# A change to a kernel

A Trainium2 kernel in raw Bass. Each change is traced through the code before it is run; then its result is given, and at the end why.

## The inputs

From the reference program:

~~~python
D_MODEL = 1024
BATCH = 1
SEQ = 512
DEPTH = 2
HEAD_DIM = 64
ROPE_THETA = 10000.0
EPS = 1e-6
NEG_INF = -1e30
Q_BLOCK = 128
MLA_HEADS = 8
MLA_Q_RANK = 256
MLA_KV_RANK = 128
MLA_NOPE_DIM = 64
MLA_ROPE_DIM = 32
MLA_V_DIM = 64
DIL_PATTERNS = ((128, 1), (512, 4), (2048, 16))
DIL_HEADS_PER_GROUP = 4
DIL_HEADS = DIL_HEADS_PER_GROUP * len(DIL_PATTERNS)
BAND_BLOCK = 128
NA_HEADS = 8
NA_KH = 8
NA_KW = 16
GRID_W = 64
N_BRANCH = 3
D_FF = -(-(8 * D_MODEL) // (3 * 256)) * 256
A_COLS = MLA_Q_RANK + MLA_KV_RANK + MLA_ROPE_DIM
B_COLS = 3 * DIL_HEADS * HEAD_DIM
C_COLS = 3 * NA_HEADS * HEAD_DIM
G_COLS = N_BRANCH * D_MODEL
IN_COLS = A_COLS + B_COLS + C_COLS + G_COLS
IN_SPLITS = (MLA_Q_RANK, MLA_Q_RANK + MLA_KV_RANK, A_COLS, A_COLS + B_COLS, A_COLS + B_COLS + C_COLS)
A_OUT = MLA_HEADS * MLA_V_DIM
B_OUT = DIL_HEADS_PER_GROUP * HEAD_DIM
C_OUT = NA_HEADS * HEAD_DIM
N_MIXERS = 2
N_RET = (DEPTH + 1) // 2
N_LRU = DEPTH // 2
RET_HEADS = D_MODEL // 256
def setup_inputs(seed=0):
    out = dict(first_inputs(seed))
    for name, value in second_inputs(seed + 1).items():
        if name != "x":
            out[name + "_2"] = value
    return out
def setup_inputs(seed=0):
    import zlib
    import numpy as np
    out = dict(_drawn_inputs(seed))
    spreads = {}
    factors = {'g_mix': 7.623, 'g_q': 8.0, 'g_kv': 8.0, 'lru_gate_b_2': 23.541, 'g_ffn': 3.283}
    for name, (base, spread) in spreads.items():
        noise = np.random.default_rng([zlib.crc32(name.encode()), seed]).standard_normal(out[name].shape)
        drawn = base * np.exp(spread * noise) if base else spread * noise
        out[name] = __import__('jax').numpy.asarray(drawn.astype(out[name].dtype))
    for name, factor in factors.items():
        out[name] = (out[name] * factor).astype(out[name].dtype)
    return out
~~~

## The kernel

This version passes the check below. Parts that the changes do not touch are left out, as marked.

~~~python
import concourse.bass as bass
from concourse import mybir
import numpy as np
from contextlib import ExitStack
F32 = mybir.dt.float32
F32R = mybir.dt.float32r
BF16 = mybir.dt.bfloat16
ALU = mybir.AluOpType
ACT = mybir.ActivationFunctionType
AX = mybir.AxisListType
NT = 8
S = 512
FF = 22
LW = 12
# ... lines 15 to 21 stand in the diff
A0, B0, C0, G0 = 0, 416, 2720, 4256
BPERM = list(range(0, 16)) + list(range(32, 48)) + list(range(16, 32)) + list(range(48, 64))
SWAP = list(range(16, 32)) + list(range(0, 16))
HALVES = ((slice(0, 64), slice(64, 128)), (slice(64, 128), slice(0, 64)))
BIG = 3e38
COLS = {}
def _col(name, n):
    COLS[name] = (sum(c for _, c in COLS.values()), n)
for _l in range(2):
    _col(f"g_mix{_l}", 8)
    _col(f"g_ffn{_l}", 8)
    _col(f"g_q{_l}", 2)
    _col(f"g_kv{_l}", 1)
_col("g_final", 8)
for _l in range(2):
    for _j in range(4):
        _col(f"norm{_l}{_j}", 8)
for _j in range(4):
    _col(f"conv{_j}", LW)
_col("conv_b", LW)
_col("gb_r", LW)
_col("gb_i", LW)
_col("a_param", LW)
NCOL = sum(c for _, c in COLS.values())
SEMS = (
    "mm", "st", "qk", "tp", "pv",
    "wh", "zh", "hi", "rr", "cp", "ex", "th",
    "wl", "zl", "lo", "sq", "ev", "mn", "rc", "xx", "rv",
    "pw", "sc", "pl",
    "rawf", "raw0", "raw1", "raw2", "raw3", "cst0", "cst", "idn", "tab", "rct", "kct", "msk", "cb0", "cb1", "dec", "ret", "out", "out2",
) + tuple(f"xi{i}" for i in range(8))
class Book:
    def __init__(self):
# ... lines 55 to 60 stand in the diff
    def needs(self, c):
        c = min(c, len(self.ring) - 1)
        after = self.s_next(c)
        return max([r[-1] for r in self.ring[max(0, c - 8):c + 1]] + ([after[-1]] if after else []))
class Dry:
    def matmul(self, *args, **kw):
        return self
    transpose = activation = tensor_tensor = tensor_scalar = scalar_tensor_tensor = tensor_copy = matmul
    memset = reciprocal = stream_shuffle = tensor_reduce = tensor_tensor_reduce = matmul
    bn_stats = bn_aggr = tensor_tensor_scan = dma_start = then_inc = matmul
class Line:
    def __init__(self, m, book, e=None, sems=None):
        self.m, self.book, self.e, self.sems = m, book, e or Dry(), sems
        self.passed, self.count, self.level, self.last = {}, {}, 0, None
    next, carried = 0, -1
    def weights(self, upto, least=-1):
        pass
    def wait_ge(self, sem, *event):
        key = (sem,) + event
        at = self.book.level.get(key, 0)
        least = max(self.carried, self.book.halved.get(key, -1))
        self.weights(at, least)
        self.carried = least
        self.level = max(self.level, at)
        if self.sems is not None:
            n = self.book.number[key]
            if self.passed.get(sem, 0) < n:
                self.e.wait_ge(self.sems[sem], n)
                self.passed[sem] = n
    def tell(self, sem, *event, by=1):
        self.count[sem] = n = self.count.get(sem, 0) + by
        for one in (event if isinstance(event[0], tuple) else (event,)):
            key = (sem,) + one
            assert self.sems is None or self.book.number[key] >= n, key
            self.book.number[key] = max(n, self.book.number.get(key, 0))
            self.book.level[key] = self.level
            self.book.halved[key] = max(self.carried, self.next - 1)
        self.last = (sem, n)
        return (self.sems[sem] if self.sems is not None else None), by
    def end(self, stage, eng):
        sem, n = self.last
        self.book.fence[stage, eng] = sem
        self.book.number[sem, "end", stage, eng] = n
        self.book.level[sem, "end", stage, eng] = self.level
    def after(self, stage, *engines):
        for eng in engines:
            if (stage, eng) in self.book.fence:
                self.wait_ge(self.book.fence[stage, eng], "end", stage, eng)
def b32(ap):
    return ap.bitcast(F32)
def part(ap, i, n=512):
# ... lines 112 to 120 left out
def ends(sizes, slots):
    out, left, g = [], 0, 0
    for n in slots:
        left += n
        out.append([])
        while g < len(sizes) and left >= sizes[g]:
            left -= sizes[g]
            out[-1].append(g)
# ... lines 129 to 131 left out
class Mem:
    def __init__(self, nc, ctx, A):
# ... lines 134 to 138 left out
        self.s_raw = [self.place("s_raw0", o, 1024 * RAWS)]
        self.raw = [self.s_raw[0][:, 1024 * i:1024 * i + 1024] for i in range(RAWS)]
# ... lines 141 to 143 left out
        self.wl = [self.place(f"wl{i}", o + 1024 * i, 1024, F32R) for i in range(RING)]
# ... lines 145 to 183 left out
    def block1(self):
# ... lines 185 to 197 left out
        self.m_p = [T(f"m_p{i}", o) for i, o in enumerate((52, 53, 54, 59))]
# ... lines 199 to 209 left out
        self.b_pt12 = [T(f"b_pt12{i}", o, .5) for i, o in enumerate((51, 51.5, 17, 17.5))]
        self.b_mask = T("b_mask", 52, 2.25, BF16)
        self.b_yt, self.b_yf = T("b_yt", 54.25), T("b_yf", 55.25)
        self.c_v = T("c_v", 22, 8, R)
        self.c_k = [[T(f"c_k{s}{i}", 30 + 2.5 * s + 1.25 * i, 1.25, R) for i in range(2)] for s in range(2)]
        self.c_kl = [T(f"c_kl{s}", o, 1.25, R) for s, o in enumerate((51.75, 53, -2))]
        self.c_q = [[T(f"c_q{s}{i}", o + i, 1, R) for i in range(2)] for s, o in enumerate((57.25, 35))]
        self.c_p = [T(f"c_p{i}", o, .5) for i, o in enumerate((37, 37.5, 38, 38.5, 51.25, 59.25))]
        self.c_pt = [(T("c_pth0", 39, 2, R), T("c_ptl0", 41, 2, R)), (T("c_pth1", 43, 2, R), T("c_ptl1", 45, 2, R))]
        self.c_nb = [T("c_nb0", 47, 1.5), T("c_nb1", 48.5, 1.5)]
        self.c_kf, self.c_qf = T("c_kf", 50, 1.25), T("c_qf", 56.25)
        self.mgh, self.mgl = T("f_mgh", 22, 8, R), T("f_mgl", 30, 8, R)
        self.g = [T("f_g0", 20), T("f_g1", 21)]
        self.mh = [T(f"f_mh{i}", i, 1, R) for i in range(FF)]
        self.ml = [T(f"f_ml{i}", 22 + i, 1, R) for i in range(FF)]
        self.f_t = [[T(f"f_t{s}{i}", 44 + 4 * s + i) for i in range(4)] for s in range(2)]
        self.sp = T("sp_tmp", 56)
        self.nh, self.nl = [T(f"n_h{i}", i, 1, R) for i in range(8)], [T(f"n_l{i}", 8 + i, 1, R) for i in range(8)]
        self.hh, self.hl = [T(f"h_h{i}", 16 + i, 1, R) for i in range(HALF)], [T(f"h_l{i}", 27 + i, 1, R) for i in range(HALF)]
        self.n_x = T("n_xa", 21, 4), T("n_xb", 32, 4)
        self.n_t = T("n_ta", 25, 2), T("n_tb", 36, 2)
        self.s_s = [[T(f"s_s{i}{j}", 38 + 1.5 * i + .5 * j, .5) for j in range(3)] for i in range(2)]
        self.s_b = T("s_b", 41, 2)
        self.s_raw.append(T("s_raw1", 52, 4))
        self.raw += [self.s_raw[1][:, 1024 * i:1024 * i + 1024] for i in range(2)]
        self.th, self.tl = [[z[:, 1024 * j:1024 * j + 1024] for j in range(4)] for z in (self.z1, self.z2)]
    def block2(self, z1, z2):
        T, R = self.T, F32R
        self.x2 = [T("x2", 59)] + self.x[:7]
        self.r_oh = [T(f"r_oh{h}", 4 * h, 4, R) for h in range(3)] + [z1[:, 0:2048]]
        self.r_ol = [T(f"r_ol{h}", 12 + 4 * h, 4, R) for h in range(3)] + [z2[:, 0:2048]]
        self.r_vh, self.r_vl = T("r_vh", 24, 4, R), T("r_vl", 28, 4, R)
        self.r_sh, self.r_sl = T("r_sh", 32, 2.5, R), T("r_sl", 34.5, 2.5, R)
        self.r_q = [(T(f"r_qh{i}", 37 + i, 1, R), T(f"r_ql{i}", 39 + i, 1, R)) for i in range(2)]
        self.r_k = [(T(f"r_kh{i}", 41 + i, 1, R), T(f"r_kl{i}", 43 + i, 1, R)) for i in range(2)]
        self.r_g, self.r_d = T("r_g", 45, 4), T("r_d", 49)
        self.r_co, self.r_si = T("r_co", 50), T("r_si", 51)
        self.r_t = [T(f"r_t{i}", 52 + i) for i in range(4)]
        self.r_r1 = T("r_r1", 58)
        self.r_on = [T("r_on0", 56), T("r_on1", 57), self.r_r1, self.sqa]
        self.mb = [T(f"mb{i}", 44 + i) for i in range(8)]
        self.u_us = [(T(f"u_ush{i}", 26.25 + 2 * i, 1, R), T(f"u_usl{i}", 27.25 + 2 * i, 1, R)) for i in range(4)]
        self.u_hy = [(T(f"u_hyh{i}", i, 1, R), T(f"u_hyl{i}", 10 + i, 1, R)) for i in range(10)] + self.u_us[0:2]
        self.u_pad = [T(f"u_pad{i}", 20 + 1.0625 * i, 1.0625) for i in range(2)]
        self.u_uc = [T(f"u_uc{i}", 22.25 + i) for i in range(4)]
        self.u_g = [[T(f"u_g{s}{i}", 34.25 + 2 * s + i) for i in range(2)] for s in range(4)]
        self.u_t = [[T(f"u_t{s}{i}", 42.25 + 3 * s + i) for i in range(3)] for s in range(2)]
        self.u_y = [T(f"u_y{i}", 48.25 + i) for i in range(4)]
        self.u_q = [T(f"u_q{i}", 52.25 + i) for i in range(2)]
        self.u_h = [T(f"u_h{i}", 54.25 + i) for i in range(2)]
class Pe(Line):
    def __init__(self, *args):
        super().__init__(*args)
# ... lines 263 to 274 stand in the diff
        self.slots, self.slot, self.first = n, self.slot % n, first
        for slot in range(n, 4):
            self.held.pop(slot, None)
    def mm(self, out, l, r, start, stop, inside=False):
        return self.e.matmul(out, l, r, start=start, stop=stop, skip_group_check=inside)
    def tr(self, out, in_):
        return self.e.transpose(out, in_, self.m.ident)
    def claim(self, b, sem, *event):
        if b in self.tenant:
            self.wait_ge(*self.tenant[b])
        self.tenant[b] = (sem,) + event
        return self.m.bank[b]
    def take(self, descs):
        n = len(descs)
        if self.pos + n > 8:
            self.skip()
            self.chunk += 1
            self.level, self.next = self.chunk, self.chunk + 1
            self.pos = 0
            self.book.ring.append(("p", self.load()))
        a = slice(self.pos * 128, (self.pos + n) * 128)
        c, s = self.chunk, self.chunk % RING
        key = (c,) if c else (c, self.pos // 4)
        self.pos += n
        self.book.plan[-1] += descs
        return c, self.m.wh[s][:, a], self.m.wl[s][:, a], key
    def skip(self):
        if self.chunk >= 0:
            self.book.plan[-1] += [None] * (8 - self.pos)
        self.pos = 8
# ... lines 305 to 311 stand in the diff
        self.level, self.next, self.pos = self.chunk, self.chunk + 1, 8
        self.book.ring.append(("s", part, unit, *loads))
        c, s = self.chunk, self.chunk % RING
        return c, self.m.wh[s], self.m.wl[s], (c,)
    def product(self, w, side, x, k0, out, fresh, *event):
        for k in range(4):
            cs = slice(512 * side + 128 * k, 512 * side + 128 * k + 128)
            xh, xl = x(k0 + k)
            self.wait_ge("wh", *w[3])
            self.mm(out, w[1][:, cs], xh, fresh and k == 0, False, True)
            self.mm(out, w[1][:, cs], xl, False, False, True)
            self.wait_ge("wl", *w[3])
            t = self.mm(out, w[2][:, cs], xh, False, k == 3, True)
        t.then_inc(*self.tell("mm", event, *self.spent(w)))
    def spent(self, w):
        n = self.turn[w[0]] = self.turn.get(w[0], 0) + 1
        return [("w", w[0])] if self.book.turns.get(w[0]) == n else []
    def tile(self, n, k, K, x, desc, b, free):
        w = self.take([desc(n, k)])
        out = self.claim(b, *free) if k == 0 else self.m.bank[b]
        xh = x[0](k)
        self.wait_ge("wh", *w[3])
        self.mm(out, w[1], xh, k == 0, False)
        self.mm(out, w[1], x[1](k), False, False)
        self.wait_ge("wl", *w[3])
        t = self.mm(out, w[2], xh, False, k == K - 1)
        said = self.spent(w) + ([("acc",) + n] if k == K - 1 else [])
        if said:
            t.then_inc(*self.tell("mm", *said))
    def group(self, tiles, K, x, desc, banks, frees, extra={}, ks=None):
        for k in ks or range(K):
            for n, b, free in zip(tiles, banks, frees):
                self.tile(n, k, K, x, desc, b, free)
            if k in extra:
                extra[k]()
    def steps(self, n, K, x, desc, b, free):
        for k in range(K):
            self.tile(n, k, K, x, desc, b, free)
            yield
    def turned(self, keys, nt, K, x, desc, banks, frees, extra={}, width=None):
        width = width or 128 * nt
        for k in range(K):
            w = self.take([desc(j, k) for j in range(nt)])
            for t in range(4):
                out = (self.claim(banks[t], *frees[t]) if k == 0 else self.m.bank[banks[t]])[:, 0:width]
                xh = x[0](k, t)
                self.wait_ge("wh", *w[3])
                self.mm(out, xh, w[1][:, 0:width], k == 0, False)
                self.mm(out, x[1](k, t), w[1][:, 0:width], False, False)
                self.wait_ge("wl", *w[3])
# ... lines 362 to 367 left out
    def halves(self, tiles, K, x, desc, banks, frees, extra={}, one_bank=True):
# ... lines 369 to 371 left out
        for h in range(2):
            c = slice(256 * h, 256 * h + 256)
            for k in range(K):
                for i, n in enumerate(tiles):
                    if h == 0:
                        kept.append(self.take([desc(n, k)]))
# ... lines 378 to 387 left out
                    self.wait_ge("wl", *w[3])
# ... lines 389 to 424 left out
    def sums(self, ps, at, src, start):
        for r in range(4):
            first = start and r == 0
            i = self.mm(ps[:, at + r:at + r + 1], part(src, r, 128), self.m.ones, first, first or r == 3, not first)
# ... lines 429 to 447 left out
def pieces(c):
    if c:
        return [((c,), None, slice(0, 1024))]
    return [((0, 0), "rawf", slice(0, 512)), ((0, 1), "raw0", slice(512, 1024))]
def landed(L, n):
    slot = L.book.loads[n][0]
    L.wait_ge(*(("raw0", 0, 1) if n == 0 else (f"raw{slot}", n)))
def raw_of(m, book, n):
    return m.raw[book.loads[n][0]]
class Splitter(Line):
    def __init__(self, *args):
        super().__init__(*args)
        self.next, self.lead, self.inside = 0, 0, False
    def weights(self, upto, least=-1):
        while not self.inside and self.next <= min(max(upto + self.lead, least), self.book.chunks - 1):
            self.inside = True
            self.split(self.next)
            self.next += 1
            self.inside = False
    def ahead(self):
        self.weights(self.level + 2 - self.lead)
    def ahead_of(self, level):
        self.weights(level + 2 - self.lead)
    def reach(self, mark, n):
        self.weights(self.book.mark[mark] + n - self.lead)
class Act(Splitter):
    def cp(self, out, in_, scale=1.0):
        return self.e.activation(out, in_, ACT.Copy, scale=scale)
    def fn(self, out, in_, func, **kw):
        return self.e.activation(out, in_, func, **kw)
    def split(self, c):
        if c >= RING:
            self.wait_ge("mm", "w", c - RING)
        if self.book.ring[c][0] == "s":
            self.high_s(c, *self.book.ring[c][1:])
            return
        for piece in pieces(c) if c else pieces(c)[0:1]:
            self.high(c, *piece)
    def high(self, c, key, sem, cut):
        m, n = self.m, self.book.ring[c][1]
        if sem:
            self.wait_ge(sem, *key)
        else:
            landed(self, n)
        self.cp(m.wh[c % RING][:, cut], raw_of(m, self.book, n)[:, cut]).then_inc(*self.tell("wh", *key))
    def high_s(self, c, part, unit, a, b):
        m, wh = self.m, self.m.wh[c % RING]
        src = m.s_raw[self.book.loads[a][0] // 2]
        if part == 0:
# ... lines 497 to 503 stand in the diff
            self.cp(wh, m.s_b).then_inc(*self.tell("wh", c))
        else:
            landed(self, b)
            self.cp(wh[:, 0:512], src[:, 1536:2048]).then_inc(*self.tell("wh", c))
class Dve(Splitter):
    lag = 0
    def weights(self, upto, least=-1):
        super().weights(upto, least - self.lag)
    def tt(self, out, a, b, op):
        return self.e.tensor_tensor(out, a, b, op)
    def ts(self, out, a, s1, s2, op0, op1):
        return self.e.tensor_scalar(out, a, s1, s2, op0, op1)
    def stt(self, out, a, s, b, op0, op1):
        return self.e.scalar_tensor_tensor(out, a, s, b, op0, op1)
    def lo(self, out, src, hi):
        return self.e.tensor_tensor(out, src, b32(hi), ALU.subtract)
    def lo_scaled(self, out, src, scale, hi):
        return self.e.scalar_tensor_tensor(out, src, scale, b32(hi), ALU.mult, ALU.subtract)
    def min_sum(self, out, s, add, init, acc):
        return self.e.tensor_tensor_reduce(out, s, add, 1.0, init, ALU.add, ALU.min, acc)
    def split(self, c):
        after = self.book.s_next(c)
        if after:
            self.sums(*after[2:])
        if self.book.ring[c][0] == "s":
            self.low_s(c, *self.book.ring[c][1:])
            return
        for piece in pieces(c) if c else pieces(c)[0:1]:
            self.low(c, *piece)
    def low(self, c, key, sem, cut):
        m, n = self.m, self.book.ring[c][1]
        self.wait_ge("wh", *key)
        said = (key, ("rel", n)) if sem != "rawf" else (key,)
        self.lo(m.wl[c % RING][:, cut], raw_of(m, self.book, n)[:, cut], m.wh[c % RING][:, cut]).then_inc(*self.tell("wl", *said))
    free_b = None
    def sums(self, unit, a, b):
        m = self.m
        src = m.s_raw[self.book.loads[a][0] // 2]
        landed(self, a)
        landed(self, b)
        if self.free_b:
            self.wait_ge("wl", *self.free_b)
        self.tt(m.s_b, src[:, 0:1024], src[:, 512:1536], ALU.add).then_inc(*self.tell("wl", "S1", *unit))
        self.wait_ge("wl", "S1", *unit)
        self.tt(src[:, 512:1024], m.s_b[:, 512:1024], src[:, 0:512], ALU.add).then_inc(*self.tell("wl", "S2", *unit))
    def low_s(self, c, part, unit, a, b):
        m, wh, wl = self.m, self.m.wh[c % RING], self.m.wl[c % RING]
        src = m.s_raw[self.book.loads[a][0] // 2]
        self.wait_ge("wh", c)
        if part == 0:
            self.lo(wl, src[:, 0:1024], wh).then_inc(*self.tell("wl", c))
        elif part == 1:
            self.lo(wl, src[:, 1024:2048], wh).then_inc(*self.tell("wl", (c,), ("rel", b)))
        elif part == 2:
            self.lo(wl, m.s_b, wh).then_inc(*self.tell("wl", c))
# ... lines 559 to 568 stand in the diff
    def ts(self, out, a, s1, s2, op0, op1):
        return self.e.tensor_scalar(out, a, s1, s2, op0, op1)
    def rsqrt(self, out, v, n):
        return self.e.tensor_tensor(out, v, self.m.negh[:, 0:n], ALU.pow)
class Sp(Line):
    def __init__(self, *args):
        super().__init__(*args)
        self.loaded, self.inside = 0, False
    def load(self, n):
        m = self.m
        slot, after = self.book.loads[n]
        if after:
            self.wait_ge(*after)
        self.e.dma_start(m.raw[slot], m.A["wts"][n]).then_inc(*self.tell(f"raw{slot}", n, by=16))
    def weights(self, upto, least=-1):
        while not self.inside and self.loaded <= self.book.needs(max(upto + 2, least)):
            self.inside = True
            self.load(self.loaded)
            self.loaded += 1
            self.inside = False
def x_of(m, N):
    return m.x2 if N[0] == "ret" else m.x
def scalar_x(L, N, i, g, also=None):
    m = L.m
    x = x_of(m, N)[i]
    L.cp(m.zh[i], x, g[:, i:i + 1]).then_inc(*L.tell("zh", *N, i))
    if i > 1:
        L.wait_ge("sq", *N, i - 1)
    L.fn(m.sqt if i else m.sqa, x, ACT.Square).then_inc(*L.tell("cp", "sq", *N, i))
    if also is not None:
        if i > 1:
            L.wait_ge("sq", "b", *N, i - 1)
        L.fn(m.sp if i else m.sqb, x, ACT.Square, scale=also[:, i:i + 1]).then_inc(*L.tell("cp", "sqb", *N, i))
def vector_x(L, N, i, g, also=False):
    m = L.m
    L.wait_ge("zh", *N, i)
    L.lo_scaled(m.zl[i], x_of(m, N)[i], g[:, i:i + 1], m.zh[i]).then_inc(*L.tell("zl", *N, i))
    if i:
        if i > 1:
            L.wait_ge("sq", *N, i - 1)
        L.wait_ge("cp", "sq", *N, i)
        L.tt(m.sqa, m.sqa, m.sqt, ALU.add).then_inc(*L.tell("sq", *N, i))
        if also:
            if i > 1:
                L.wait_ge("sq", "b", *N, i - 1)
            L.wait_ge("cp", "sqb", *N, i)
            L.tt(m.sqb, m.sqb, m.sp, ALU.add).then_inc(*L.tell("sq", "b", *N, i))
def vector_stat(L, N):
    m = L.m
    L.wait_ge("st", "stat", *N)
# ... lines 619 to 638 left out
    L.loaded = 2
# ... lines 640 to 644 left out
    L.lead = 0
# ... lines 646 to 671 left out
def a_desc(n, k):
    _, l, j = n
    return ("w_in", (l,), 128 * k, range(128 * j, 128 * j + 128))
def b_desc(n, k):
    _, l, p, g, w = n
# ... lines 677 to 686 left out
def tensor_bv(L, l, p, extra={}):
# ... lines 688 to 690 left out
def scalar_bv(L, l, p, rs=range(4)):
# ... lines 692 to 703 left out
def vector_bv(L, l, p, rs=range(4)):
# ... lines 705 to 711 left out
def scalar_b(L, n):
    _, l, p, g, w = n
    L.wait_ge("mm", "acc", *n)
    L.cp(L.m.b_qk[p][2 * g + w], L.m.bank[b_bank(n)], -0.125 if w == 0 else 1.0).then_inc(*L.tell("cp", *n))
def b_bank(n):
    _, l, p, g, w = n
# ... lines 718 to 720 left out
def vector_b_shift(L, n):
    _, l, p, g, w = n
# ... lines 723 to 732 left out
def gpsimd_b(L, n):
    _, l, p, g, w = n
# ... lines 735 to 738 left out
def vector_b_add(L, n):
    _, l, p, g, w = n
# ... lines 741 to 744 left out
    L.turned = n
# ... lines 746 to 751 left out
def tensor_mix(L, l):
# ... lines 753 to 768 left out
    def first_q():
        for _ in tensor_q(L, l, 0):
# ... lines 771 to 782 left out
    for t in range(4):
# ... lines 784 to 787 left out
        L.wait_ge("wl", *w[3])
# ... lines 789 to 794 left out
    L.lead = 1
# ... lines 796 to 839 left out
    L.lead = 1
# ... lines 841 to 852 left out
    L.turned = ("b_tab", l)
# ... lines 854 to 905 left out
def tensor_k(L, l, p):
# ... lines 907 to 913 left out
    L.wait_ge("wl", *w[3])
# ... lines 915 to 937 left out
def tensor_q(L, l, h):
# ... lines 939 to 942 left out
    for k in range(2):
# ... lines 944 to 949 left out
        L.wait_ge("wl", *w[3])
# ... lines 951 to 972 left out
def scalar_exp(L, i, P, src, *key):
    m, c = L.m, i % 8
    L.fn(P, src, ACT.Exp, scale=-1.0, bias=m.mn[:, c:c + 1], accum_out=m.den[:, c:c + 1]).then_inc(*L.tell("ex", *key, i))
def vector_div(L, i, *key):
    m, c = L.m, i % 8
    L.lag = RAWS
    L.wait_ge("ex", *key, i)
    L.lag = 0
# ... lines 981 to 989 left out
def values_bank(key, h):
    if key[0] != "mla":
        return 7
    return {6: 7, 7: 4}.get(h, (1, 7)[h % 2])
# ... lines 994 to 1020 left out
def tensor_mla(L, l):
# ... lines 1022 to 1031 left out
    def unit(i):
# ... lines 1033 to 1066 left out
        for _ in range((0, 1, 1, 1, 2, 1, 1, 1)[i % 8]):
            next(rest, None)
    for i in range(32):
        unit(i)
    return {0: lambda: unit(32), 1: lambda: unit(33), 2: lambda: unit(34), 4: lambda: unit(36)}
def turn_bank(j):
    return {29: 4, 31: 5}.get(j, (6, 3)[j % 2])
def scalar_mla(L, l):
    m = L.m
    L.lead = 0
# ... lines 1077 to 1107 left out
    L.lead = 0
# ... lines 1109 to 1153 left out
def gate_desc(n, k):
    _, l, br, i = n
    o = G0 + 1024 * br + 128 * i
    return ("w_in", (l,), 128 * k, range(o, o + 128))
def proj_desc(n, k):
    _, l, br, i = n
# ... lines 1160 to 1167 left out
        return 4, L.tiles_of(m.ya, ("pl", "y", "mla", l, 3))
# ... lines 1169 to 1189 left out
    L.fn(G, G, ACT.Tanh, scale=0.5).then_inc(*L.tell("th", "g", l, br, i))
# ... lines 1191 to 1210 left out
def cv_desc(n, k):
    _, l, i = n
# ... lines 1213 to 1237 left out
ENDS = {0: ends([8] * 6, SLOTS[0]) + [[]] * 8,
        1: ends([{"g": 8, "p": 4}[x] for x, _ in FILL_V], SLOTS[1]) + [[]] * 8}
def at(p, i, back):
    return [(FILL_V if p else FILL_B)[g] for g in ENDS[p][i - back]] if i >= back else []
def tensor_dil(L, l, p, extra={}):
# ... lines 1243 to 1247 left out
    else:
        n = [("cv", l, i) for i in range(4)]
        L.group(n, 8, L.z_whole(), cv_desc, range(4), [("ev",) + x for x in n])
        for i in range(2):
            for k, _ in enumerate(tensor_gate(L, l, 0, i)):
                if k in (2, 5):
                    tensor_cv_turn(L, l, 2 * i + k // 4)
            for _ in tensor_proj(L, l, 0, i):
# ... lines 1256 to 1285 left out
    for i in range(12):
# ... lines 1287 to 1298 left out
        if i < 8:
            if i % 2 == 0:
                L.wait_ge("ev", "b", l, p, 2, 1)
                sb = L.claim(5, "mn", *key, i + 1, 1)
                for n, (rr, g) in enumerate(((r, 0), (r, 2), (r + 1, 0), (r + 1, 2))):
# ... lines 1304 to 1325 left out
        for _ in range((SLOTS[p] + [0] * 8)[i]):
            next(rest)
def scalar_dil(L, l, p):
    m = L.m
    key = ("dil", l, p)
    L.lead = 1
# ... lines 1332 to 1334 left out
    for h, (own, other) in enumerate(HALVES):
# ... lines 1336 to 1347 left out
    L.lead = 0
    L.ahead()
    for i in range(13):
        for n in () if p else at(p, i, 1):
            scalar_b(L, ("b", l, 1) + n)
        first = i % 2 and 3 <= i < 8
        if first:
# ... lines 1355 to 1368 left out
        if i < 8 and not first:
# ... lines 1370 to 1387 left out
    L.lead = 1
# ... lines 1389 to 1417 left out
    L.lead = 0
# ... lines 1419 to 1479 left out
def c_desc(n, k):
    _, l, p, w = n
# ... lines 1482 to 1494 left out
def scalar_c_q(L, l, p):
# ... lines 1496 to 1499 left out
    for h, (own, other) in enumerate(HALVES):
        L.cp(q[h][own], m.c_qf[own]).then_inc(*L.tell("hi", "cq", l, p, h))
def vector_c_q_lo(L, l, p):
    m, q = L.m, L.m.c_q[p % 2]
    for h, (own, other) in enumerate(HALVES):
# ... lines 1505 to 1516 left out
def scalar_c_k(L, l, p):
# ... lines 1518 to 1521 left out
    for h, (own, other) in enumerate(HALVES):
# ... lines 1523 to 1537 left out
ENDS_N = ends([{"q": 8, "k": 8, "g": 8, "p": 2}[x] for x, _ in FILL_N], SLOTS_N)
def at_n(i, back):
    return [FILL_N[g] for g in ENDS_N[i - back]] if i >= back else []
def tensor_nbr(L, l):
# ... lines 1542 to 1544 left out
    for p in range(2):
        for w in range(2):
            for _ in tensor_c(L, l, p, w):
# ... lines 1548 to 1555 left out
    for it in range(19):
# ... lines 1557 to 1577 left out
        if it >= 4 and it % 2 == 0:
# ... lines 1579 to 1585 left out
            for n, (kt, x) in enumerate(seq):
# ... lines 1587 to 1592 left out
        for _ in range(SLOTS_N[it]):
# ... lines 1594 to 1597 left out
    L.lead = 1
# ... lines 1599 to 1601 left out
    L.lead = 0
# ... lines 1603 to 1631 left out
    L.lead = 1
# ... lines 1633 to 1639 left out
    L.lead = 0
# ... lines 1641 to 1709 left out
def wo_desc(n, k):
    _, l, i = n
    return ("w_o", (l,), 128 * k, range(128 * i, 128 * i + 128))
def w2_desc(n, k):
    _, l, i = n
# ... lines 1715 to 1717 left out
def tensor_out(L, l):
    m = L.m
    for i in range(8):
        for _ in tensor_gate(L, l, 2, i):
            pass
        for _ in tensor_proj(L, l, 2, i):
# ... lines 1724 to 1736 left out
    L.lead = 1
# ... lines 1738 to 1744 left out
    L.lead = 2
# ... lines 1746 to 1750 left out
    L.lead = 1
# ... lines 1752 to 1760 left out
    L.lead = 2
    vector_residual(L, ("ffn", l), "wo", l, m.col(f"g_ffn{l}"), pair_bank)
def vector_residual(L, N, what, l, g, bank, also=False):
# ... lines 1764 to 1783 left out
def vector_mid_in(L, F, i, w, banks=None):
# ... lines 1785 to 1806 left out
    L.fn(t, a, ACT.Tanh, scale=0.5).then_inc(*L.tell("th", *F, i))
# ... lines 1808 to 1810 left out
def gpsimd_mids(L, F):
    for i in range(FF):
# ... lines 1813 to 1818 left out
def scalar_mids(L, F):
    L.lead = 2
    for i in range(FF + 1):
        if i:
            scalar_mid(L, F, i - 1)
        if i < FF:
            scalar_mid_gate(L, F, i)
        L.ahead()
def vector_mids(L, F):
    L.lead = 2
    for i in range(FF + 1):
        if i < FF:
# ... lines 1831 to 1834 left out
        if i < FF:
# ... lines 1836 to 1845 left out
def w13_desc(n, k):
    _, l, w, i = n
    return (("w1", "w3")[w], (l,), 128 * k, range(128 * i, 128 * i + 128))
def unit_banks(i):
    if KINDS[i] == "S":
# ... lines 1851 to 1856 left out
def w2_half(half):
    return lambda n, k: w2_desc(n, k + HALF * half)
def after_ffn1(l):
    return ("mix", 1) if l == 0 else ("ret", 0)
def half_mids(L, F, half):
    m = L.m
    def hi(k):
        L.wait_ge("hi", *F, k + HALF * half)
        return m.hh[k]
    def lo(k):
        L.wait_ge("lo", *F, k + HALF * half)
# ... lines 1868 to 1888 left out
def tensor_unit(L, F, l, i, tail):
    m = L.m
    unit = F + (i,)
    at = slice(128 * i, 128 * i + 128)
    loads = L.s_loads()
    tile = lambda w, k: (("w1", "w3")[w], (l,), 128 * k, range(128 * i, 128 * i + 128))
    L.book.plan[loads[0]] += [tile(w, k) for w in range(2) for k in range(4)]
    L.book.plan[loads[1]] += [tile(w, k) for w in (1, 0) for k in range(4, 8)]
    w = L.s_chunk(0, unit, loads)
    A, B, C, D = unit_banks(i)
    a = L.claim(A, "cp", "g1", *unit)[:, 0:256]
    L.product(w, 0, normed_quarter(L, F, 0), 0, a, True, "P1", *unit)
    b = L.claim(B, "ev", "s2", *unit)[:, 0:256]
    L.product(w, 1, token_sum(L, F, 1), 0, b, True, "P6", *unit)
    tail()
    w = L.s_chunk(2, unit, loads)
    c = L.claim(C, "ev", "u6", *unit)[:, 0:256]
    L.product(w, 0, token_sum(L, F, 2), 0, c, True, "P7", *unit)
    d = L.claim(D, "ev", "g2", *unit)[:, 0:256]
    L.product(w, 1, token_sum(L, F, 0), 0, d, True, "P5", *unit)
    w = L.s_chunk(3, unit, loads)
    L.wait_ge("cp", "s1", *unit)
    L.product(w, 0, normed_quarter(L, F, 0), 4, a, False, "P2", *unit)
    def last():
        w = L.s_chunk(1, unit, loads)
        L.wait_ge("ev", "s3", *unit)
        L.product(w, 0, token_sum(L, F, 3), 0, c, False, "Q4", *unit)
        L.wait_ge("ev", "u7", *unit)
        L.product(w, 1, normed_quarter(L, F, 1), 4, d, False, "P3", *unit)
# ... lines 1918 to 1920 left out
def tensor_units(L, F, l, units):
    tail = nothing
    for i in units:
        if KINDS[i] == "N" and L.slots == RAWS:
            L.use_slots(4, ("mm", "acc") + F + (0, 0))
        if KINDS[i] == "S":
            tail = tensor_unit(L, F, l, i, tail)
        else:
            n = [F + (w, i) for w in range(2)]
            x = L.z_whole() if KINDS[i] == "U" else normed(L, F)
# ... lines 1931 to 1933 left out
def tensor_ffn1(L, l):
    F, N, nxt = ("f", l), ("ffn", l), after_ffn1(l)
    quad = [F + (w, i) for i in range(2) for w in range(2)]
    L.group(quad, 8, L.z(*N), w13_desc, range(4), [("ev",) + n for n in quad], {3: L.stat(N), 5: L.spread(N)})
    tensor_units(L, F, l, range(2, HALF))
    for j in range(0, 8, 2):
        n = [("w2a", l, j), ("w2a", l, j + 1)]
        L.group(n, HALF, half_mids(L, F, 0), w2_half(0), [w2a_bank(j), w2a_bank(j + 1)],
                [("xx", "half", l, j + i) for i in range(2)])
    tensor_units(L, F, l, range(HALF, FF))
    L.use_slots(RAWS)
    for j in range(0, 8, 2):
        n = [("w2", l, j), ("w2", l, j + 1)]
        L.group(n, HALF, half_mids(L, F, 1), w2_half(1), [w2_bank(j), w2_bank(j + 1)],
                [("xx",) + nxt + (j + i,) for i in range(2)])
def last_plain(F):
    i = KINDS.index("N") - 1
# ... lines 1951 to 1997 left out
def scalar_s1(L, F, i):
    m = L.m
    L.wait_ge("mm", "P1", *F, i)
    if i > 1 and KINDS[i - 2] == "S":
        L.wait_ge("ev", "s2", *F, i - 2)
    L.cp(s_of(m, i)[0], m.bank[unit_banks(i)[0]][:, 0:256]).then_inc(*L.tell("cp", "s1", *F, i))
def vector_s2(L, F, i):
# ... lines 2005 to 2008 left out
    if KINDS[i - 2] == "S":
        L.wait_ge("ev", "u6", *F, i - 2)
    L.tt(s2, s1, m.bank[unit_banks(i)[1]][:, 0:256], ALU.subtract).then_inc(*L.tell("ev", "s2", *F, i))
def vector_s3(L, F, i):
# ... lines 2013 to 2017 left out
    L.wait_ge("ev", "s2", *F, i)
    if KINDS[i - 2] == "S":
        L.wait_ge("ev", "u7", *F, i - 2)
    L.tt(s3, c, s2, ALU.add).then_inc(*L.tell("ev", "s3", *F, i))
    L.wait_ge("mm", "P5", *F, i)
    L.wait_ge("ev", "s3", *F, i)
    if KINDS[i - 2] != "N":
        L.wait_ge("pl", *F, i - 2)
    L.tt(half(b, 1), d, s3, ALU.add).then_inc(*L.tell("ev", "u7", *F, i))
def scalar_g1(L, F, i):
    m = L.m
    L.wait_ge("mm", "P2", *F, i)
    if KINDS[i - 2] != "N":
        L.wait_ge("ev", "u", *F, i - 2)
    L.cp(half(m.f_t[i % 2][0], 0), m.bank[unit_banks(i)[0]][:, 0:256]).then_inc(*L.tell("cp", "g1", *F, i))
def vector_unit_out(L, F, i):
    m = L.m
    s1, s2, s3 = s_of(m, i)
    a, t, b, mf = m.f_t[i % 2]
    c, d = (m.bank[n][:, 0:256] for n in unit_banks(i)[2:])
    L.wait_ge("mm", "P3", *F, i)
    if KINDS[i - 2] != "N":
        L.wait_ge("ev", "u", *F, i - 2)
    L.tt(half(a, 1), d, s2, ALU.add).then_inc(*L.tell("ev", "g2", *F, i))
    L.wait_ge("mm", "Q4", *F, i)
    L.tt(half(b, 0), c, s2, ALU.add).then_inc(*L.tell("ev", "u6", *F, i))
def scalar_unit_gate(L, F, i):
    m = L.m
    a, t, b, mf = m.f_t[i % 2]
    if KINDS[i] == "N":
        L.wait_ge("mm", "acc", *F, 0, i)
        a = m.bank[unit_banks(i)[0]]
    else:
        L.wait_ge("cp", "g1", *F, i)
        L.wait_ge("ev", "g2", *F, i)
    if KINDS[i - 2] == "N":
        L.wait_ge("ev", "fm", *F, i - 2)
    else:
        L.wait_ge("pl", *F, i - 2)
    L.fn(t, a, ACT.Tanh, scale=0.5).then_inc(*L.tell("th", *F, i))
def vector_unit_gate(L, F, i):
    m = L.m
    a, t, b, mf = m.f_t[i % 2]
    L.wait_ge("th", *F, i)
    if KINDS[i] == "S":
        L.stt(t, t, 1.0, a, ALU.add, ALU.mult).then_inc(*L.tell("ev", "u", *F, i))
        return
    g, u = unit_banks(i)
    L.stt(t, t, 1.0, m.bank[g], ALU.add, ALU.mult).then_inc(*L.tell("ev", ("u",) + F + (i,), F + (0, i)))
    L.wait_ge("mm", "acc", *F, 1, i)
# ... lines 2068 to 2073 stand in the diff
        return
    L.wait_ge("ev", "u", *F, i)
    if KINDS[i] == "U":
        L.wait_ge("ev", *F, 1, i)
    else:
        L.wait_ge("ev", "u6", *F, i)
        L.wait_ge("ev", "u7", *F, i)
    if i > 1:
        L.wait_ge("lo", *F, i - 2)
    L.tt(mf, t, b, ALU.mult).then_inc(*L.tell("pl", *F, i))
def scalar_half_mid(L, F, l, i):
    m = L.m
    L.wait_ge(*((("ev", "fm") if KINDS[i] == "N" else ("pl",)) + F + (i,)))
    if i >= HALF:
        L.wait_ge("mm", "acc", "w2a", l, 7)
    L.cp(m.hh[i % HALF], m.f_t[i % 2][3], -0.5 if KINDS[i] == "S" else 1.0).then_inc(*L.tell("hi", *F, i))
def vector_half_mid(L, F, i):
    m = L.m
    L.wait_ge("hi", *F, i)
    mf, hi, lo = m.f_t[i % 2][3], m.hh[i % HALF], m.hl[i % HALF]
    i_ = L.lo_scaled(lo, mf, -0.5, hi) if KINDS[i] == "S" else L.lo(lo, mf, hi)
    i_.then_inc(*L.tell("lo", *F, i))
def scalar_units(L, F, l, units):
    for i in (*units, None):
        prev = units[-1] if i is None else i - 1
        first = i == units[0] and i > 0 and i == HALF
        if i is not None and KINDS[i] == "S":
            scalar_s1(L, F, i)
        if not first and KINDS[prev] == "S":
            scalar_unit_gate(L, F, prev)
        if not first:
            scalar_half_mid(L, F, l, prev)
        if i is not None and KINDS[i] == "N":
            scalar_unit_gate(L, F, i)
        if i is not None and KINDS[i] == "S":
            scalar_g1(L, F, i)
        L.ahead()
def vector_units(L, F, units):
    for i in (*units, None):
        prev = units[-1] if i is None else i - 1
        first = i == units[0] and i == HALF
        if i is not None and KINDS[i] == "S":
            vector_s2(L, F, i)
        if not first and KINDS[prev] == "S":
            vector_unit_out(L, F, prev)
            vector_unit_gate(L, F, prev)
        if i is not None and KINDS[i] == "S":
            vector_s3(L, F, i)
        if not first:
            vector_half_mid(L, F, prev)
        if i is not None and KINDS[i] == "N":
            vector_unit_gate(L, F, i)
        L.ahead()
def scalar_ffn1(L, l):
    m, nxt, F = L.m, after_ffn1(l), ("f", l)
    first = KINDS.index("N")
    scalar_rows(L, ("ffn", l))
    L.lead = 2
    for i in range(first):
        if i:
            scalar_half_mid(L, F, l, i - 1)
        else:
            scalar_normed(L, F, range(0, 4))
        scalar_mid_gate(L, F, i)
        if i < 2:
            scalar_normed(L, F, range(4 + 2 * i, 6 + 2 * i))
        L.ahead()
    for j in T_ORDER:
        scalar_token_sum(L, F, j)
        L.ahead()
    scalar_units(L, F, l, range(first, HALF))
    scalar_units(L, F, l, range(HALF, FF))
    if l:
        L.wait_ge("ev", "g00")
    for i in range(8):
        L.wait_ge("xx", *nxt, i)
        scalar_x(L, nxt, i, m.col("norm00") if l else m.col("g_mix1"), m.col("g_final") if l else None)
def vector_ffn1(L, l):
    m, nxt, F = L.m, after_ffn1(l), ("f", l)
    first = KINDS.index("N")
    vector_stat(L, ("ffn", l))
    L.wait_ge("rr", "ffn", l)
    L.lead = 2
    vector_normed_x(L, F, l)
    for i in range(first):
        vector_mid_in(L, F, i, 0, unit_banks(i))
        vector_mid_in(L, F, i, 1, unit_banks(i))
        if i:
            vector_half_mid(L, F, i - 1)
        if i < 2:
            vector_normed(L, F, range(4 * i, 4 * i + 4))
        vector_mid_gate(L, F, i)
        if i == 1:
            vector_token_sums(L, F)
        L.ahead()
    for j in T_ORDER:
        vector_token_sum(L, F, j)
        L.ahead()
    vector_units(L, F, range(first, HALF))
    for j in range(8):
        L.wait_ge("mm", "acc", "w2a", l, j)
        L.tt(m.x[j], m.x[j], m.bank[w2a_bank(j)], ALU.add).then_inc(*L.tell("xx", "half", l, j))
    vector_units(L, F, range(HALF, FF))
    if l == 0:
        softplus(L)
    else:
        L.tt(m.col("norm00"), m.col("g_final"), m.col("norm00"), ALU.mult).then_inc(*L.tell("ev", "g00"))
    vector_residual(L, nxt, "w2", l, m.col("norm00") if l else m.col("g_mix1"), w2_bank, l == 1)
# ... lines 2182 to 2187 stand in the diff
        e, q, y = [L.m.sp[:, 12 * i:12 * i + 12] for i in (2, 3, 1)]
        L.tt(e, q, y, ALU.pow).then_inc(*L.tell("pl", "sp"))
def sync_ffn1(L, l):
    pass
def softplus(L):
    m = L.m
    a = m.col("a_param")
    na, y, e, q, s2, p = [m.sp[:, 12 * i:12 * i + 12] for i in range(6)]
    step = [0]
    def told(i):
        step[0] += 1
        if step[0] in (8, 16):
            L.weights(L.level + step[0] // 8)
        i.then_inc(*L.tell("ev", "sp", step[0]))
        L.wait_ge("ev", "sp", step[0])
    L.ts(na, a, -1.0, 0.0, ALU.mult, ALU.max)
    told(L.ts(y, a, -1.0, 1.0, ALU.mult, ALU.mult))
    L.tt(y, a, y, ALU.min)
    L.e.memset(q, float(np.e)).then_inc(*L.tell("ev", "sp", "y"))
    L.wait_ge("pl", "sp")
    told(L.ts(q, e, 2.0, 1.0, ALU.add, ALU.mult))
    told(L.e.reciprocal(q, q))
    told(L.tt(q, q, e, ALU.mult))
    told(L.tt(s2, q, q, ALU.mult))
    told(L.ts(p, s2, 1.0 / 19, 1.0 / 17, ALU.mult, ALU.add))
    for c in (15, 13, 11, 9, 7, 5, 3, 1):
        told(L.tt(p, p, s2, ALU.mult))
        told(L.ts(p, p, 1.0 / c, 1.0, ALU.add, ALU.mult))
    told(L.tt(p, p, q, ALU.mult))
    told(L.ts(p, p, 2.0, 1.0, ALU.mult, ALU.mult))
    told(L.tt(p, p, na, ALU.add))
    L.ts(m.sp2, p, 2.0, 1.0, ALU.mult, ALU.mult)
    L.ts(m.sp4, p, -4.0, 1.0, ALU.mult, ALU.mult)
    L.ts(m.hgr, m.hgr, 0.5, 1.0, ALU.mult, ALU.mult)
    L.ts(m.hgi, m.hgi, 0.5, 1.0, ALU.mult, ALU.mult).then_inc(*L.tell("ev", "soft"))
def near(h):
    return 4 * (h % 2)
def far(h):
    return 4 - near(h)
def ret_desc(n, k):
    what, h, j = n
    o = {"rq": 0, "rk": 1024}[what] + 256 * h + 128 * j
    return ("ret_w_in_2", (0,), 128 * k, range(o, o + 128))
def ret_wide(base, h):
    def desc(j, k):
        o = base + 512 * h + 128 * j
        return ("ret_w_in_2", (0,), 128 * k, range(o, o + 128))
    return desc
def qk_bank(what, h, j):
# ... lines 2237 to 2254 left out
def tensor_ret(L):
# ... lines 2256 to 2268 left out
    def scores(h, kt):
        def go():
            q0, n, _ = ret_keys(h, kt)
# ... lines 2272 to 2305 left out
    for h in range(4):
# ... lines 2307 to 2318 left out
        L.turned(keys, 4, 8, L.z_tokens(), ret_wide(4096, h), [near(h) + (2, 3, 0, 1)[t] for t in range(4)],
                 [("ev",) + n for n in keys], {k: values(h, qt) for qt, k in enumerate((2, 3, 5, 7))})
    x = ret_x(L)
    first, second = [[("m", "ret", n) for n in ns] for ns in ((0, 1), (2, 3))]
    L.group(first, 16, x, ret_out_desc, (0, 1), [("ev",) + n for n in first], {2 * t + 4: turn(3, t) for t in range(4)}, range(12))
    L.group(second, 16, x, ret_out_desc, (2, 3), [("ev",) + n for n in second], {}, range(12))
    L.group(first, 16, x, ret_out_desc, (0, 1), [None] * 2, {}, range(12, 16))
# ... lines 2326 to 2351 left out
        before = ("rq", h) if what == "rk" else ("rk", h - 1) if h > 1 else ("rq", 0)
# ... lines 2353 to 2438 left out
    L.fn(part(m.r_g, t), m.bank[gate_at(h, t)], ACT.Tanh, scale=m.hcol[:, t:t + 1]).then_inc(*L.tell("th", "rg", h, t))
# ... lines 2440 to 2451 left out
    L.lead = 1
# ... lines 2453 to 2487 left out
    L.lead = 1
# ... lines 2489 to 2582 left out
def tensor_post_pair(L, s, i, K, x, desc, ks=None):
    n = [("m", s, j) for j in (i, i + 1) if j < 7]
    L.group(n, K, x, desc, [POST_BANK[s][j[2]] for j in n], [("ev",) + j for j in n], {}, ks)
# ... lines 2586 to 2605 left out
def tensor_post(L, s, K, x, desc, start=4, extra={}):
# ... lines 2607 to 2635 left out
    L.lead = 2
# ... lines 2637 to 2640 left out
        L.fn(m.sqt if n else m.sqa, m.bank[POST_BANK[s][n]], ACT.Square, scale=POST_SCALE[s]).then_inc(
            *L.tell("cp", "msq", s, n))
    scalar_m7(L, s, 0)
    if nxt:
        L.lead = 1
# ... lines 2646 to 2669 left out
    L.lead = 2
# ... lines 2671 to 2679 left out
    L.lead = 1
# ... lines 2681 to 2747 left out
def f2_in_desc(n, k):
    _, l, w, i = n
    o = 128 * i + FF * 128 * w
    return ("ffn_w_in_2", (l,), 128 * k, range(o, o + 128))
def f2_out_desc(n, k):
    _, s, i = n
    return ("ffn_w_out_2", (int(s[2]),), 128 * k, range(128 * i, 128 * i + 128))
def tensor_ffn2(L, l):
    F, s, prev = ("f2", l), f"f2{l}", ("ret", "lru")[l]
# ... lines 2757 to 2761 left out
    first = [F + wi for wi in ((0, 0), (1, 0), (0, 1))]
    banks = [f_bank(n[3], n[2]) for n in first]
    L.skip()
    L.book.mark["z2", prev] = L.chunk + 1
    L.halves(first, 8, L.z_by_half("z2", prev), f2_in_desc, [banks, banks], [[("ev",) + n for n in first]] * 2,
# ... lines 2767 to 2769 left out
    for i in range(2, FF):
        n = [F + (w, i) for w in range(2)]
        L.group(n, 8, L.z_whole(), f2_in_desc, [f_bank(i, w) for w in range(2)], [("ev",) + x for x in n],
                {0: squares, 2: rows} if i == 2 else {})
    x = mids_of(L, F)
    tensor_post_pair(L, s, 0, FF, x, f2_out_desc)
    tensor_post_pair(L, s, 2, FF, x, f2_out_desc)
    if l == 0:
        tensor_post(L, s, FF, x, f2_out_desc)
    else:
        before_last, with_last, rows1 = tensor_half(L, s, 1)
        tensor_post(L, s, FF, x, f2_out_desc, extra={(1, 16): before_last})
# ... lines 2782 to 2814 left out
def lru_gate_desc(n, k):
    _, which, i, b = n
# ... lines 2817 to 2838 left out
        L.group(ns, 8, L.z_whole(), lru_desc, [bank(n[1]) for n in ns], [("ev",) + n for n in ns], extra)
# ... lines 2840 to 2918 left out
    L.fn(q, q, ACT.Tanh, scale=0.044715 * 0.7978845608028654).then_inc(*L.tell("th", "y", n))
# ... lines 2920 to 2944 left out
        L.fn(G[2], G[0], ACT.Tanh, scale=C, bias=C).then_inc(*L.tell("th", "t", j))
# ... lines 2946 to 2951 left out
        L.fn(G[3], G[0], ACT.Exp, scale=C, bias=C).then_inc(*L.tell("ex", "x", j))
# ... lines 2953 to 2958 left out
        L.fn(G[3], G[3], ACT.Identity, bias=m.ones).then_inc(*L.tell("cp", "v", j))
# ... lines 2960 to 2989 left out
        L.fn(G[4], G[3], ACT.Identity, scale=-0.5, bias=L.m.neg1).then_inc(*L.tell("cp", "aa", j))
# ... lines 2991 to 3037 left out
    L.lead = 1
# ... lines 3039 to 3087 left out
    L.lead = 1
# ... lines 3089 to 3223 left out
def numbered(m):
    book = Book()
    for _ in range(2):
        pe = Pe(m, book)
        tensor_program(pe)
        book.turns = pe.turn
    book.chunks = len(book.ring)
    return book
def level(m, book):
    for _ in range(6):
# ... lines 3234 to 3238 left out
def two_blocks(nc, m, book, ctx):
# ... lines 3240 to 3243 left out
    def _(e):
        tensor_program(Pe(m, book, e, sems))
    @block.scalar
    def _(e):
        scalar_program(Act(m, book, e, sems))
    @block.vector
    def _(e):
        vector_program(Dve(m, book, e, sems))
    @block.gpsimd
    def _(e):
        gpsimd_program(Pool(m, book, e, sems))
    @block.sync
    def _(e):
        sync_program(Sp(m, book, e, sems))
def rope_half(dim, theta):
    pos = np.arange(S, dtype=np.float32)
# ... lines 3260 to 3264 left out
def constants():
    c, s = rope_half(32, 10000.0)
    cc, ss = np.concatenate([c, c]), np.concatenate([-s, s])
    one = np.ones((64, S), np.float32)
# ... lines 3269 to 3284 left out
    rel = np.arange(512)[None, :] - i[:, None]
    dec = np.stack([np.where(rel >= 0, np.exp(np.maximum(rel, 0) * g), 0.0) / 16.0 for g in lg]).astype(np.float32)
# ... lines 3287 to 3289 left out
def neighbour_bias(rpb):
    q, x = np.arange(128)[:, None], np.arange(256)[None, :]
    out = []
    for t in (0, 1, 3):
# ... lines 3294 to 3298 left out
        out.append(np.where(ok[None, None], rpb[:, :, dr, dc], np.float32(-1e30)))
# ... lines 3300 to 3302 left out
def pack(plan, inputs):
    w = np.zeros((len(plan), 128, 1024), np.float32)
    for c, tiles in enumerate(plan):
        for p, d in enumerate(tiles):
# ... lines 3307 to 3314 left out
def layout(inputs):
    a = {n: np.asarray(v) for n, v in inputs.items()}
    d = constants()
    d["xT"] = np.ascontiguousarray(in_remainders(a["x"][0].T).reshape(8, 128, S).transpose(1, 0, 2).reshape(128, 8 * S))
# ... lines 3319 to 3332 left out
def kernel(**inputs):
# ... lines 3334 to 3341 left out
    A["out"] = nc.dram_tensor("out_0", (128, 8 * S), F32, kind="ExternalOutput").ap()
    with ExitStack() as ctx:
        m = Mem(nc, ctx, A)
        book = numbered(m)
# ... lines 3346 to 3351 left out
    return np.ascontiguousarray(o.reshape(128, 8, S).transpose(2, 1, 0).reshape(1, S, 1024))
~~~

## The check

Each version is built for the chip and then run in the instruction-level simulator with its race detector on. The run must end, and the outputs must be finite and agree with the reference within bounds. A version can fail by a data race, a semaphore race, a deadlock, NaN or inf, wrong values, a read of memory that it has not written, or a refusal by the build. The simulator fills memory that was never written with NaN and refuses most reads of bytes that still belong to an earlier tile.

## Change 1, to the kernel above

~~~diff
--- before.py
+++ after.py
@@ -15,7 +15,7 @@
 RING = 3
 RAWS = 2
 HALF = 11
-KINDS = "UUUUNNSSNSS" + "SSNSSNSSNSS"
+KINDS = "UUUUNNSSSSS" + "SSSSSSSSSSS"
 RET_AT = (0, 512, 896, 1152)
 EPS = 1e-6
 MLA_SCALE = 96.0 ** -0.5
@@ -55,6 +55,8 @@
         self.number, self.level, self.halved, self.fence = {}, {}, {}, {}
         self.plan, self.turns, self.mark = [], {}, {}
         self.ring, self.loads = [], []
+    def s_at(self, part, unit):
+        return [c for c, r in enumerate(self.ring) if r[0:3] == ("s", part, unit)][0]
     def s_next(self, c):
         c += 1
         return self.ring[c] if c < len(self.ring) and self.ring[c][0] == "s" and self.ring[c][1] == 0 else None
@@ -263,12 +265,12 @@
         self.tenant, self.chunk, self.pos, self.turn = {}, -1, 8, {}
         self.book.plan, self.book.ring, self.book.loads = [], [], []
         self.slots, self.slot, self.held, self.first = RAWS, 0, {}, None
-    def load(self):
+    def load(self, sem="wl"):
         n, slot = len(self.book.plan), self.slot
         self.slot = (slot + 1) % self.slots
         self.book.plan.append([])
-        self.book.loads.append((slot, ("wl", "rel", self.held[slot]) if slot in self.held else self.first))
-        self.held[slot] = n
+        self.book.loads.append((slot, self.held.get(slot, self.first)))
+        self.held[slot] = sem, "rel", n
         return n
     def use_slots(self, n, first=None):
         self.skip()
@@ -305,7 +307,7 @@
     def s_loads(self):
         self.skip()
         self.slot = (self.slot + self.slot % 2) % self.slots
-        return [self.load() for _ in range(2)]
+        return [self.load("pl"), self.load("wl")]
     def s_chunk(self, part, unit, loads):
         self.skip()
         self.chunk += 1
@@ -497,7 +499,7 @@
             self.wait_ge("wl", "S2", *unit)
             self.cp(wh, src[:, 0:1024]).then_inc(*self.tell("wh", c))
         elif part == 1:
-            self.wait_ge("wl", "S4", *unit)
+            self.wait_ge("pl", "S4", *unit)
             self.cp(wh, src[:, 1024:2048]).then_inc(*self.tell("wh", c))
         elif part == 2:
             self.wait_ge("wl", "S1", *unit)
@@ -559,10 +561,6 @@
             self.free_b = (c,)
         else:
             self.lo(wl[:, 0:512], src[:, 1536:2048], wh[:, 0:512]).then_inc(*self.tell("wl", c))
-            self.wait_ge("wl", c)
-            self.wait_ge("wl", "S2", *unit)
-            self.tt(src[:, 1536:2048], src[:, 512:1024], src[:, 1536:2048], ALU.add).then_inc(
-                *self.tell("wl", ("S4",) + unit, ("rel", a)))
 class Pool(Line):
     def tt(self, out, a, b, op):
         return self.e.tensor_tensor(out, a, b, op)
@@ -2068,6 +2066,15 @@
     L.wait_ge("ev", "u", *F, i)
     L.wait_ge("lo", *F, i - 2)
     L.stt(mf, m.bank[u], 0.5, t, ALU.mult, ALU.mult).then_inc(*L.tell("ev", ("fm",) + F + (i,), F + (1, i)))
+def gpsimd_s4(L, F, i):
+    unit = F + (i,)
+    c = L.book.s_at(3, unit)
+    a, b = L.book.ring[c][3:]
+    src = L.m.s_raw[L.book.loads[a][0] // 2]
+    L.wait_ge("wl", "S2", *unit)
+    L.wait_ge("wl", c)
+    L.tt(src[:, 1536:2048], src[:, 512:1024], src[:, 1536:2048], ALU.add).then_inc(
+        *L.tell("pl", ("S4",) + unit, ("rel", a)))
 def gpsimd_unit(L, F, i):
     a, t, b, mf = L.m.f_t[i % 2]
     if KINDS[i] == "N":
@@ -2182,6 +2189,10 @@
 def gpsimd_ffn1(L, l):
     gpsimd_stat(L, ("ffn", l))
     for i in range(FF):
+        if i == HALF:
+            gpsimd_s4(L, ("f", l), i)
+        if i + 1 < FF and i + 1 != HALF and KINDS[i + 1] == "S":
+            gpsimd_s4(L, ("f", l), i + 1)
         gpsimd_unit(L, ("f", l), i)
     if l == 0:
         L.wait_ge("ev", "sp", "y")
~~~

### Trace

1. Hunks in order.
 - `KINDS`: units 8, 13, 16 and 19 change from N to S. The order is now U 0-3, N 4-5, S 6-21. This drives ring chunks, banks, `f_t`, `s_s` and the `KINDS[i - 2]` waits.
 - `Book.s_at`: finds the ring index of a part of a unit.
 - `Pe.load`: stores the whole release event per raw slot, with a semaphore name.
 - `s_loads`: load a is released on `pl`, load b on `wl`.
 - `high_s` part 1: waits `pl S4` instead of `wl S4`.
 - `low_s` part 3: the fourth sum is gone, with its waits on `wl c` and `S2` and its tells `S4` and `rel a`.
 - `gpsimd_s4`: the same sum on Pool, on `src[:, 1536:2048]`, telling `pl`.
 - `gpsimd_ffn1`: calls it for unit i+1 before unit i, and for unit 11 at i=11.

2. Is every S unit served once? At i=4, `KINDS[5]` is N, so no call. i=5 gives s4(6), i=6 gives s4(7), and i=9 gives s4(10). i=10 is excluded by `i + 1 != HALF`. i=11 gives s4(11) then s4(12), and i=20 gives s4(21). At i=21, `i + 1 < FF` is false. That makes sixteen calls for sixteen S units.

3. Do the names resolve? Ring entries are `("s", part, unit, *loads)`, and `r[0:3] == ("s", part, unit)` matches with unit `("f", l, i)`. `ring[c][3:]` is a, b. The wait `("wl", c)` is the key that `tell("wl", c)` writes. `tell("pl", ("S4",) + unit, ("rel", a))` has a tuple first, so both keys are recorded. The SP's `wait_ge(*after)` receives `("pl", "rel", a)`. Ordinary loads keep `wl`, which `low` tells as `("rel", n)`; b is told by part 1. A `first` event or None comes from `held.get` as before. `use_slots` pops only by slot.

4. Data order of the moved sum. It reads columns 512:1024 (S2's result) and reads and writes 1536:2048. S2 is covered by `wait_ge("wl", "S2", *unit)`. Columns 1536:2048 are read by Act in part 3 (`cp(wh[:, 0:512], src[:, 1536:2048])`) and by Vector in `lo(wl[:, 0:512], src[:, 1536:2048], ...)`. Vector's read waits `wh c`, and the sum waits `wl c` of part 3, so both reads are over. The landing of b was awaited by Vector in `sums`, before that same `wl`. The sum of S1 reads only 512:1536 and is earlier on `wl`.

5. Readers after it. Act part 1 waits `pl S4`. Vector part 1 has `self.wait_ge("wh", c)`, whose Act producer waited `pl S4`. Release of b (columns 1024:2048) follows that read. Release of a (columns 0:1024) is told by the Pool sum. Part 0's Act copy and Vector subtraction precede it: chunk 0 of a unit comes before chunk 3 in the ring, and `wl` of chunk 3 carries a higher count. The DMA over a therefore has an order against all readers, the Pool read included.

6. Operand rules. The Pool sum has SBUF float32 inputs and output, no PSUM, on 128 partitions. The Trainium skill's GPSIMD page warns that a Pool instruction reading another core's partitions needs a wait; here each core stays on its own partitions, and the inputs come from Vector and DMA. Contention with Vector over the shared port costs time only.

7. Can the new Pool order deadlock? Number the ring for middle unit i=9: c0(9)=0, c1(8)=1, c2(9)=2, c3(9)=3, c0(10)=4, c1(9)=5. Pool does s4(9), then unit(8). Act's `scalar_half_mid(8)` waits `pl 8`, so s4(9) needs `wl` 3 before Vector depends on Act's later work. Vector at i=9 runs s2(9), then `vector_unit_out(8)`, whose wait on P3(8) has level 1; with lead 2 it splits up to 3 before waiting. So `wl` 3 is issued ahead of everything that needs `pl 8`.

8. What does that split need? `split(3)` first runs `sums` for unit 10, which needs loads into the pair held by unit 8. Its a waits S4(8), on Pool before unit(7); its b waits the low part of chunk 1, earlier on Vector. Chunk 1 needs Act's high, which needs S4(8) again. Then `wh` 3 needs chunk 0 spent (`RING` 3), reached by P6(9). Act splits 3 at its wait for `g2(8)`, level 1, before `pl 8`. This closes.

9. Vector's `vector_s3(9)` has level 2, so it splits 4 and waits `wh` 4. Act splits 4 and 5 in `scalar_g1(9)`, after half_mid(8), needing `pl 8`. Pool unit(8) needs u(8), u6(8), u7(8) and lo(6), all earlier on Vector, and s4(9), already fed. Act's split of 4 waits S2(10), done in Vector's split 3; its split of 5 waits S4(9) and chunk 2 spent. Chunk 2's `wl` exists and its bank claims wait `u6`/`g2` of earlier units, already told. No cycle.

10. The half boundary. Unit 10 ends with c1(10), then eleven w2a chunks, then c0(11), c2(11), c3(11), c0(12), c1(11). If s4(11) preceded unit(10), Vector's half_mid(10) would stall far before c3(11); the code puts it after unit(10). Vector reaches c3(11) at its wait on P6(11) (level c0(11), plus 2). Act needs S4(11) only when splitting c1(11) in `scalar_g1(11)`. Then s4(12) needs c3(12), split at P3(11) with level c1(11); c3(12) is two after it. Good.

11. First S unit: s4(6) precedes Pool unit(5), which is N and not waited on through `pl`. Pool unit(3), which `scalar_half_mid(3)` needs, is earlier. P6(6) at c0(6) plus 2 covers c3(6).

12. Do three S units in a row break double buffers? Unit 8 now follows S 6 on the same parity. `scalar_s1` waits s2(6), s2 waits u6(6), s3 waits u7(6), b's second half waits `pl 6`, `g1` and `g2` wait u(6), the gate waits `pl 6`, and mf waits lo(6). b's first half is written later on Vector than the `pl 6` wait. `s_b` is rewritten after `free_b`, set by part 2, ahead of chunk 3 where the next `sums` runs.

13. Banks: the body of `unit_banks` is left out. Adjacent S pairs of both parities (6-7, 9-10) already occur in the passing code, and each claim waits the tenant's last read (g1, s2, u6, g2). The remaining S adjacencies are repeats of these provided the table goes by parity, which is unseen.

14. After the units, `use_slots(RAWS)` drops slots 2 and 3. The last Pool write is followed by Act and Vector part 1 reads that wait on it, so later Vector and PE events cover it. Levels of `pl` keys are recomputed from Pool's waits; `wl` of chunk 3 carries Vector's level at issue, so it forces no earlier split.

15. Accuracy: four more units use summed operands, split high and low as before. The error grows a little in the same manner as units that already pass.

16. Weighing: no fault found. The riskiest access is the Pool write of `src[:, 1536:2048]`; `L.wait_ge("wl", c)` and Act's `wait_ge("pl", "S4", *unit)` close it. What remains is the unseen bank table, the level iteration and the tolerance. The forecast is a pass.

Verdict before the run: it passes the check (chance of passing: 83 in 100).

### Result

The version passed the check. It also gave the right result on a Trainium2 chip.

## Why change 1 passed

A near version deadlocked:

~~~text
DeadlockException: Deadlock detected!
simulate(): machine quiescent with 45 timeline(s) still parked — deadlock:
  core 0 I-20386: parked on SemWait { wait: SyncWait { sync_type: semaphore, id: 100, ant_name: Some("mm"), wait_mode: sem_ge_imm, wait_value: Some(238), wait_reg: None }, receive_overhead_ns: 4 }
  core 0 I-25216: parked on SemWait { wait: SyncWait { sync_type: semaphore, id: 105, ant_name: Some("wh"), wait_mode: sem_ge_imm, wait_value: Some(119), wait_reg: None }, receive_overhead_ns: 7 }
[cut]
~~~

From that version to this one:

~~~diff
--- before.py
+++ after.py
@@ -2190,5 +2190,7 @@
     gpsimd_stat(L, ("ffn", l))
     for i in range(FF):
-        if i + 1 < FF and KINDS[i + 1] == "S":
+        if i == HALF:
+            gpsimd_s4(L, ("f", l), i)
+        if i + 1 < FF and i + 1 != HALF and KINDS[i + 1] == "S":
             gpsimd_s4(L, ("f", l), i + 1)
         gpsimd_unit(L, ("f", l), i)
~~~

The easiest place to break is the boundary at `HALF` = 11, because the fourth sum now sits on Pool in line with `gpsimd_unit`. `gpsimd_s4` for unit 11 waits `("wl", c)` for its part 3. In the ring, that chunk follows eleven w2a chunks. Those matmuls read `hh`, including unit 10's entry, which `scalar_half_mid` fills only after `pl` for unit 10.

With `if i == HALF:` and `i + 1 != HALF`, Pool finishes unit 10 before it asks for unit 11's sum. The near version asked first, so unit 10's `pl` came after a chunk that PE could reach only past w2a. `Line.wait_ge` also passes `halved` on as `least`, so an Act wait on that `pl` demands early weight splits. With `RING = 3`, those wait for PE to spend w2a chunks.

The two printed waits, `mm` at 238 and `wh` at 119, fit a weight split waiting for PE and a consumer waiting for that split. Which engines they are is likely Act and Vector; the message does not name them and is cut.

The data order holds by `wait_ge("wl", "S2", *unit)` and `wait_ge("wl", c)` before the sum, and Act's `wait_ge("pl", "S4", *unit)` after it. These rules come from the code.

The trace in hindsight. The forecast was right. Step 10 decided it: it placed unit 11's sum after unit 10 and predicted the stall otherwise, though it named only Vector's half_mid(10), which the cut message does not confirm.

Step 4 is false in "reads only 512:1536": S1 adds `src[:, 0:1024]` and `src[:, 512:1536]`, so it reads 0:1536. The order still holds.

Step 14 is false in "forces no earlier split": the event also carries `halved`, which `wait_ge` turns into `least`, and through `carried` it reaches those who wait on `pl`.

Step 13 rested on the left-out `unit_banks`, and step 9's level for `vector_s3` partly on left-out lines. The pass settles banks, levels and tolerance for the simulator; the chip run separately gave the right result.

To carry over. When a sum that waits for a streamed weight chunk moves to another engine's in-order queue, check at every phase boundary that no earlier chunk in the ring needs the work queued behind it, and follow the split demands that each wait carries.
